# A change to a kernel

A Trainium2 kernel in Tile. Each change is traced through the code before it is run; then its result is given, and at the end why.

## The inputs

From the reference program:

~~~python
D_MODEL = 1024
BATCH = 1
SEQ = 1024
DEPTH = 1
CHUNK = 64
D_MIX = D_MODEL
HEAD_DIM = 64
SGU_WIDTH = D_MIX // 4
SGU_HEADS = SGU_WIDTH // HEAD_DIM
SGU_BLOCK = 128
S5_WIDTH = D_MIX // 4
S5_GROUP = 16
S5_N_GROUPS = S5_WIDTH // S5_GROUP
S5_STATE = 64
S5_DT_MIN = 0.001
S5_DT_MAX = 0.1
ATTN_WIDTH = D_MIX // 2
ATTN_HEADS = ATTN_WIDTH // HEAD_DIM
BAND_CHUNKS = 9
BAND = BAND_CHUNKS * CHUNK
MAX_REL = 256
IN_COLS = 2 * SGU_WIDTH + S5_WIDTH + 3 * ATTN_WIDTH
OUT_NORM_GROUP = 64
N_EXPERT_GROUPS = 4
EXPERTS_PER_GROUP = 4
N_EXPERTS = N_EXPERT_GROUPS * EXPERTS_PER_GROUP
TOP_K = 2
D_EXPERT = D_MODEL // 4
EPS = 1e-6
NEG_INF = -1e30
kernel_name = "hybrid_chunk_causal_parallel_heads_hmoe"
~~~

The reference program's inputs, by name, type and shape:

~~~text
x: float32 [1, 1024, 1024]
norm_mix: float32 [1, 1024]
w_in: float32 [1, 1024, 2304]
sgu_norm: float32 [1, 256]
sgu_w: float32 [1, 4, 128, 128]
sgu_b: float32 [1, 4, 128]
s5_lambda_re: float32 [1, 16, 64]
s5_lambda_im: float32 [1, 16, 64]
s5_log_dt: float32 [1, 16]
s5_b_re: float32 [1, 16, 64, 16]
s5_b_im: float32 [1, 16, 64, 16]
s5_c_re: float32 [1, 16, 16, 64]
s5_c_im: float32 [1, 16, 16, 64]
s5_d: float32 [1, 256]
s5_glu_w: float32 [1, 256, 256]
s5_glu_b: float32 [1, 256]
q_norm: float32 [1, 64]
k_norm: float32 [1, 64]
rel_bias: float32 [1, 8, 513]
out_norm: float32 [1, 1024]
w_out: float32 [1, 1024, 1024]
norm_ffn: float32 [1, 1024]
router_group_w: float32 [1, 1024, 4]
router_group_b: float32 [1, 4]
router_expert_w: float32 [1, 4, 1024, 4]
router_expert_b: float32 [1, 4, 4]
w_gate: float32 [1, 16, 1024, 256]
w_up: float32 [1, 16, 1024, 256]
w_down: float32 [1, 16, 256, 1024]
~~~

## The kernel

This version passes the check below. Parts that the changes do not touch are left out, as marked.

~~~python
import concourse.bass as bass
import concourse.tile as tile
from concourse import mybir
F32 = mybir.dt.float32
F32R = mybir.dt.float32r
BF = mybir.dt.bfloat16
I32 = mybir.dt.int32
AF = mybir.ActivationFunctionType
OP = mybir.AluOpType
AX = mybir.AxisListType
PSUM = bass.MemoryType.PSUM
DRAM = bass.MemoryType.DRAM
S = 1024
D = 1024
KD = 8
NT = 8
NH = 8
NG = 16
NE = 16
EPS = 1e-6
BIG = 1e30
MAGIC_I = 1597463007.0
RND = 12582912.0
SLOTS = 32
FARS = 9
FAR = {"z5_0", "z5_1", "kt", "vt", "y", "hg", "w1t", "w1", "cs", "cst", "zz", "f5", "w2", "tp5", "yT", "sg5", "sq5", "gluw", "x2", "h2", "rwd"}
def trunk(tc, A, dbg=None, upto="all"):
# ... lines 28 to 30 left out
    def enter(cm):
        stack.append(cm)
        return cm.__enter__()
    consts = enter(tc.tile_pool(name="consts", bufs=1))
    slots = enter(tc.tile_pool(name="slots", bufs=1))
    raws = enter(tc.tile_pool(name="raws", bufs=4))
    small = enter(tc.tile_pool(name="small", bufs=4))
    work = enter(tc.tile_pool(name="work", bufs=2))
    psum = enter(tc.tile_pool(name="psum", bufs=1, space=PSUM))
    dram = enter(tc.tile_pool(name="dram", bufs=1, space=DRAM))
    def const(name, shape, dt=F32):
        return consts.tile(shape, dt, name=name)
    def slot(name, shape, dt=F32):
        return slots.tile(shape, dt, name=name, tag="far" if name in FAR else "slot", bufs=FARS if name in FAR else SLOTS)
    def raw(name, shape):
        return raws.tile(shape, F32, name=name, tag="raw")
    def big(name, shape, dt=F32):
        return psum.tile(shape, dt, name=name, tag="big", bufs=3)
    def acc(name, shape, dt=F32):
        return psum.tile(shape, dt, name=name, tag="acc", bufs=2)
    def bc(ap, shape):
        return ap.to_broadcast(shape)
    def dump(name, view):
        if dbg is not None and name in dbg:
            sp.dma_start(dbg[name], view)
    side = []
    def tick(n=1):
        while n and side:
            try:
                next(side[0])
                n -= 1
            except StopIteration:
                side.pop(0)
    def f32(ap):
        return ap.bitcast(F32)
    def rsqrt(out, ss, n, mean):
        p = out.shape[0]
        h = small.tile([128, 16], F32, name="rq_h", tag="rq_h")
        a = small.tile([128, 16], F32, name="rq_a", tag="rq_a")
        y = small.tile([128, 16], F32, name="rq_y", tag="rq_y")
        h, a, y = h[:p, :n], a[:p, :n], y[:p, :n]
        dve.tensor_scalar(h, ss, mean, EPS, op0=OP.mult, op1=OP.add)
        dve.tensor_scalar(y.bitcast(I32), h.bitcast(I32), -0.5, MAGIC_I, op0=OP.mult, op1=OP.add)
        for it in range(3):
            dve.scalar_tensor_tensor(a, y, -0.5, h, op0=OP.mult, op1=OP.mult)
            dve.tensor_tensor(a, a, y, op=OP.mult)
            dve.scalar_tensor_tensor(out if it == 2 else y, a, 1.5, y, op0=OP.add, op1=OP.mult)
    def split(hi, lo, src, eng_lo=None):
        act.activation(hi, src, AF.Copy)
        (eng_lo or dve).tensor_tensor(lo, src, f32(hi), op=OP.subtract)
    def mm3(out, ah, al, bh, bl, first, last):
        pe.matmul(out, ah, bh, start=first, stop=False)
        pe.matmul(out, ah, bl, start=False, stop=False)
        pe.matmul(out, al, bh, start=False, stop=last)
    x = A["x"].rearrange("b s d -> (b s) d")
    xt = {}
    def load_x(tb):
        t = slot("xt", [128, D])
        sp.dma_start(t, x[tb * 128:(tb + 1) * 128, :])
        return t
    iot = const("iot", [128, 128], I32)
    pool.iota(iot, pattern=[[1, 128]], base=0, channel_multiplier=-1)
    ident = const("ident", [128, 128])
    dve.tensor_scalar(ident, iot, 0.0, None, op0=OP.is_equal)
    def junk():
        return work.tile([128, D], BF, name="junk", tag="w2")
    def bcast_row(name, src, n):
        t = slot(name, [128, n])
        act.dma_start(t, bass.AP(tensor=src.tensor, offset=src.offset, ap=[[0, 128], [1, n]]))
        return t
    gmix = bcast_row("gmix", A["norm_mix"], D)
    hT = [slot(f"hTh{k}", [128, S], F32R) for k in range(KD)]
    lT = [slot(f"hTl{k}", [128, S], F32R) for k in range(KD)]
    w_in = A["w_in"]
    def load_w(c0, n):
        his, los = [], []
        per = 1024 // n
        for r in range(KD // per):
            rw = raw("rw", [128, per, n])
            sp.dma_start(rw, w_in[r * per * 128:(r + 1) * per * 128, c0:c0 + n]
                         .rearrange("(k p) c -> p k c", p=128))
            h = slot("wh", [128, per, n], F32R)
            l = slot("wl", [128, per, n], F32R)
            split(h, l, rw)
            his += [h[:, i] for i in range(per)]
            los += [l[:, i] for i in range(per)]
        return his, los
    def proj(out, sel, w):
        his, los = w
        for k in range(KD):
            mm3(out, hT[k][:, sel], lT[k][:, sel], his[k], los[k], k == 0, k == KD - 1)
    gz = []
    def sgu_proj(tb):
        a = acc("pj", [128, 512])
        proj(a, slice(tb * 128, (tb + 1) * 128), W["sgu"])
        if tb % 2 == 0:
            gz.append(slot("gz", [128, 2, 512]))
        act.activation(gz[tb // 2][:, tb % 2], a, AF.Gelu_apprx_tanh)
    W = {}
    for pr in range(4):
        xs = [load_x(2 * pr), load_x(2 * pr + 1)]
        ss = small.tile([128, 2], F32, name="ssx")
        rs = small.tile([128, 2], F32, name="rsx")
# ... lines 134 to 137 left out
        for q in range(2):
            t = slot("xn", [128, D])
            dve.scalar_tensor_tensor(t, xs[q], rs[:, q:q + 1], gmix, op0=OP.mult, op1=OP.mult)
            xn.append(t)
        for kq in range(2):
            p = big("hTp", [128, 4, 256])
            for q in range(2):
                for k in range(4):
                    kk = 4 * kq + k
                    pe.transpose(p[:, k, q * 128:(q + 1) * 128], xn[q][:, kk * 128:(kk + 1) * 128], ident)
            for k in range(4):
                kk = 4 * kq + k
                sl = slice(pr * 256, (pr + 1) * 256)
                split(hT[kk][:, sl], lT[kk][:, sl], p[:, k])
        if pr == 0:
            W["sgu"] = load_w(0, 512)
# ... lines 154 to 161 left out
    wsh = slot("wsh", [128, 2, 4, 128], F32R)
    split(wsh[:, 0], wsh[:, 1], wsr[:, 0])
    oa = []
    def sgu():
        for tq in range(2):
            gq_ = gz[2 * tq:2 * tq + 2]
            sv = small.tile([128, 4], F32, name="sv")
            rv = small.tile([128, 4], F32, name="rv")
# ... lines 170 to 177 left out
            for t in range(4):
                dve.scalar_tensor_tensor(vn[:, t], gq_[t // 2][:, t % 2, 256:512], rv[:, t:t + 1], gsgu,
                                         op0=OP.mult, op1=OP.mult)
            split(vh, vl, vn)
            yield
            p = big("sgup", [128, 4, 4, 64])
            for h in range(4):
                hs = slice(h * 64, (h + 1) * 64)
                mm3(p[:, h], wsh[:, 0, h], wsh[:, 1, h], vh[:, :, hs], vl[:, :, hs], True, True)
            o = slot("oa", [128, 4, 256])
            for h in range(4):
                hs = slice(h * 64, (h + 1) * 64)
                for t in range(2):
                    dve.scalar_tensor_tensor(o[:, 2 * t:2 * t + 2, hs], p[:, h, 2 * t:2 * t + 2], sgb[:, h:h + 1],
# ... lines 192 to 198 left out
            so = small.tile([128, 16], F32, name="so")
            ro = small.tile([128, 16], F32, name="ro")
            dve.tensor_reduce(so, sq, axis=AX.X, op=OP.add)
            rsqrt(ro, so, 16, 1.0 / 64)
            dve.tensor_tensor(of, of, bc(ro[:, :, None], [128, 16, 64]), op=OP.mult)
            oa.append(o)
            yield
    side.append(sgu())
    W["s5"] = load_w(512, 256)
    z5 = [slot(f"z5_{i}", [128, 8, 8, 16]) for i in range(2)]
    for j in range(8):
        a = acc("pj", [128, 256])
        proj(a, slice(j, S, 8), W["s5"])
        for i in range(2):
            act.activation(z5[i][:, :, 7 - j, :], a[:, i * 128:(i + 1) * 128].rearrange("p (g h) -> p g h", g=8), AF.Copy)
# ... lines 214 to 263 left out
    SC = 6.283185
# ... lines 265 to 321 left out
    bx, by = bc_in[:, 0], bc_in[:, 1]
# ... lines 323 to 337 left out
    lagd = dram.tile([NG, 16, 15 * 16], F32, name="lagd")
# ... lines 339 to 344 left out
    dg = tmp([16, NG, 16], 16)
    dve.tensor_tensor(dg, bc(d5[:, :, None], [16, NG, 16]), bc(ident[0:16, None, 0:16], [16, NG, 16]), op=OP.mult)
    glub = const("glub", [128, 256])
    act.dma_start(glub, bass.AP(tensor=A["glu_b"].tensor, offset=A["glu_b"].offset, ap=[[0, 128], [1, 256]]))
    y5 = [slot(f"y5_{i}", [128, 8, 128]) for i in range(2)]
    u5 = [slot(f"u5_{i}", [128, 8, 128]) for i in range(2)]
    def s5():
        for h in range(2):
            p = big("s5u", [128, 8, 128])
            for g in range(8):
                pe.transpose(p[:, g, :], z5[h][:, g].rearrange("p j h -> p (j h)"), ident)
            act.activation(u5[h], p, AF.Copy)
        yield
        sh = [128, 4, 8, 16]
        for b in range(4):
# ... lines 360 to 365 left out
            for g in range(4):
                wg = t[:, 0, g].rearrange("p k h -> p (k h)")
                pe.matmul(p[:, 0, g, 0:16], wg, P3[:, g0 + g, :], start=True, stop=True)
                pe.transpose(p[:, 1, g, :], wg, ident)
            act.activation(lags[:, g0:g0 + 4, :], p[:, 0, :, 0:16], AF.Copy)
            w = slot("w1", [128, 2, 4, 128])
# ... lines 372 to 380 left out
            tt = slot("cst", [128, 2, 4, 8, 16])
            gs = slice(g0, g0 + 4)
            cA, sA = (bc(rot[:, q, gs, 0:8, None], sh) for q in range(2))
            cB, sB = (bc(rot[:, q, gs, None, 8:24], sh) for q in range(2))
# ... lines 385 to 406 left out
            yield
            w2 = slot("w2", [128, 2, 4, 8, 16])
            ar, ai = bc(akr[:, g0:g0 + 4, 1:9, None], sh), bc(aki[:, g0:g0 + 4, 1:9, None], sh)
            p3, p4 = bc(P3[:, g0:g0 + 4, None, :], sh), bc(P4[:, g0:g0 + 4, None, :], sh)
            dve.tensor_tensor(w2[:, 0], ar, p3, op=OP.mult)
            pool.tensor_tensor(w2[:, 1], ai, p4, op=OP.mult)
            dve.tensor_tensor(w2[:, 0], w2[:, 0], w2[:, 1], op=OP.add)
            dve.tensor_copy(w2[0:64, 1], w2[64:128, 0])
            dve.tensor_scalar(w2[64:128, 1], w2[0:64, 0], -1.0, None, op0=OP.mult)
            tp = slot("tp5", [128, 4, 128])
            for jr in range(8):
                sp.dma_start(tp[16 * jr:16 * jr + 16], bass.AP(tensor=lt.tensor, offset=lt.offset + g0 * 3840 + jr * 16,
                                                               ap=[[240, 16], [3840, 4], [1, 128]]))
            yield
            py = big("s5y", [128, 4, 8, 16])
            for g in range(4):
                o = py[:, g].rearrange("p i h -> p (i h)")
                for q in range(2):
                    pe.matmul(o, f[:, q, g, :], w2[:, q, g].rearrange("p i h -> p (i h)"), start=(q == 0), stop=False)
                pe.matmul(o, u5[b // 2][:, (g0 + g) % 8, :], tp[:, g, :], start=False, stop=True)
            yo = y5[b // 2][:, :, (b % 2) * 64:(b % 2) * 64 + 64].rearrange("p i (g h) -> p g i h", g=4)
            act.activation(yo, py, AF.Gelu_apprx_tanh)
            yield
        gluw = slot("gluw", [128, 2, 256])
        act.dma_start(gluw, A["glu_w"].rearrange("(k p) n -> p k n", p=128))
        for iq in range(2):
            p = big("yTp", [128, 4, 2, 128])
            for i in range(4):
                for h in range(2):
                    pe.transpose(p[:, i, h, :], y5[h][:, 4 * iq + i, :], ident)
            yT = slot("yT", [128, 4, 2, 128])
            act.activation(yT, p, AF.Copy)
            yield
            a = big("glu", [128, 4, 256])
            for i in range(4):
                for h in range(2):
                    pe.matmul(a[:, i, :], yT[:, i, h, :], gluw[:, h, :], start=(h == 0), stop=(h == 1))
            sg = slot("sg5", [128, 4, 256])
            dve.tensor_tensor(sg, a, bc(glub[:, None, :], [128, 4, 256]), op=OP.add)
            act.activation(sg, sg, AF.Sigmoid)
            for h in range(2):
                pool.tensor_tensor(y5[h][:, 4 * iq:4 * iq + 4, :], y5[h][:, 4 * iq:4 * iq + 4, :],
                                   sg[:, :, h * 128:(h + 1) * 128], op=OP.mult)
            yield
        if dbg is not None and "o_b" in dbg:
            for h in range(2):
                sp.dma_start(dbg["o_b"].rearrange("(c i) n -> c i n", i=8)[:, :, h * 128:(h + 1) * 128], y5[h])
        for h in range(2):
# ... lines 455 to 457 left out
            s5s = small.tile([128, 8, 2], F32, name="s5s")
            r5s = small.tile([128, 8, 2], F32, name="r5s")
# ... lines 460 to 462 left out
            yield
    side.append(s5())
    def qk_proj(name, w):
        out = []
        for tb in range(NT):
            a = acc("pj", [128, 512])
            proj(a, slice(tb * 128, (tb + 1) * 128), w)
            if tb % 2 == 0:
                out.append(slot(name, [128, 2, 512]))
                s16 = small.tile([128, 2, 8], F32, name="s16")
                r16 = small.tile([128, 2, 8], F32, name="r16")
            act.activation(out[-1][:, tb % 2], a, AF.Copy)
            sq = work.tile([128, 512], F32, name="sqk", tag="w2")
# ... lines 476 to 489 left out
    for tb in range(NT):
        a = acc("pj", [128, 512])
        proj(a, slice(tb * 128, (tb + 1) * 128), W["v"])
        if tb % 2 == 0:
            vt.append(slot("vt", [128, 2, 512]))
        act.activation(vt[-1][:, tb % 2], a, AF.Copy)
        tick()
# ... lines 497 to 502 left out
    bd = dram.tile([NH, 128, 767], F32, name="bd")
# ... lines 504 to 507 left out
    for h in range(NH):
# ... lines 509 to 512 left out
        pool.memset(t[64:128, 0:64], BIG)
        nbias.append(t)
    kh, kl, q2s, oc = {}, {}, {}, []
    def kq_T(i):
        pb = big("pkq", [128, 2, 4, 128])
        pk, pq = pb[:, 0], pb[:, 1]
        for p_ in range(4):
            pe.transpose(pk[:, p_], kt_[i // 2][:, i % 2, p_ * 128:(p_ + 1) * 128], ident)
        for p_ in range(4):
            pe.transpose(pq[:, p_], qt_[i // 2][:, i % 2, p_ * 128:(p_ + 1) * 128], ident)
        kp, ks = i // 2, slice((i % 2) * 128, (i % 2) * 128 + 128)
        if i % 2 == 0:
            for hq in range(2):
# ... lines 526 to 528 left out
        for r in range(2):
            rows, other = slice(64 * r, 64 * r + 64), slice(64 - 64 * r, 128 - 64 * r)
            act.activation(q2[rows, r:8:2], pq[rows], AF.Copy, scale=gq[rows])
            dve.scalar_tensor_tensor(q2[other, r:8:2], pq[rows], gq[rows], f32(q2[rows, r:8:2]),
# ... lines 533 to 541 left out
    def scores(i, h):
# ... lines 543 to 545 left out
        r = h % 2
        rows = slice(64 * r, 64 * r + 64)
        ps = big("ps", [128, 1024])
        for kp in range(j0 // 2, i // 2 + 1):
            c0, c1 = max(kp * 256, j0 * 128), min(kp * 256 + 256, (i + 1) * 128)
            o = ps[:, c0 - base:c1 - base]
            ks = slice(c0 - kp * 256, c1 - kp * 256)
            pe.matmul(o, q2s[i][:, h], kh[h // 4, kp][:, h % 4, ks], start=True, stop=False)
            pe.matmul(o, q2s[i][rows, h], kl[kp][rows, h // 2, ks], start=False, stop=True)
        off = j0 * 128 - base
        st = slot("st", [128, 640])
        mn = small.tile([128, 1], F32, name="mn")
# ... lines 558 to 562 left out
    def weighted(i, h, st, ps):
        j0 = max(0, i - 4)
        nb = i - j0 + 1
        hh, h4 = h // 4, h % 4
        pp = ps[:, 0:640].rearrange("p (b q) -> p b q", b=5)
        for b in range(nb):
            pe.transpose(pp[:, b], st[:, b * 128:(b + 1) * 128], ident)
        pt = slot("pt", [128, 5, 128])
        act.activation(pt[:, :nb], pp[:, :nb], AF.Copy)
        if h4 == 0:
            pos[0] = acc("po", [64, 4, 128])
        po = pos[0]
        for b in range(nb):
            tb = j0 + b
            pe.matmul(po[:, h4], vt[tb // 2][:, tb % 2, h * 64:h * 64 + 64], pt[:, b], start=(b == 0),
                      stop=(b == nb - 1))
        if h4 == 3:
            oT = work.tile([64, 4, 128], F32, name="ocT", tag="w2")
            act.activation(oT, po, AF.Copy)
            p2 = acc("po2", [128, 4, 64])
            for q in range(4):
                pe.transpose(p2[:, q], oT[:, q], ident[0:64, 0:64])
            rl = small.tile([128, 4], F32, name="rl")
            dve.reciprocal(rl, ols[i][:, 4 * hh:4 * hh + 4])
            dve.tensor_tensor(oc[i // 2][:, i % 2, hh * 256:hh * 256 + 256].rearrange("p (h c) -> p h c", c=64), p2,
                              bc(rl[:, :, None], [128, 4, 64]), op=OP.mult)
    kq_T(0)
    pend = []
    for i in range(NT):
        if i % 2 == 0:
            oc.append(slot("oc", [128, 2, 512]))
        ols[i] = small.tile([128, 8], F32, name="ol")
        for h in range(NH):
            pend.append((i, h) + scores(i, h))
            if len(pend) > 2:
                weighted(*pend.pop(0))
            if h == 4 and i + 1 < NT:
                kq_T(i + 1)
    while pend:
        weighted(*pend.pop(0))
    if dbg is not None and "o_c" in dbg:
        for q in range(4):
            sp.dma_start(dbg["o_c"].rearrange("(t p) c -> p t c", p=128)[:, 2 * q:2 * q + 2], oc[q])
    gffn = bcast_row("gffn", A["norm_ffn"], D)
    gout = const("gout", [128, 2, KD])
    act.dma_start(gout, A["gT"])
    wr = slot("wr", [128, KD, 20])
    act.dma_start(wr, A["w_router"].rearrange("(k p) n -> p k n", p=128))
    dve.tensor_tensor(wr, wr, bc(gout[:, 1, :, None], [128, KD, 20]), op=OP.mult)
    br = const("br", [128, 20])
    act.dma_start(br, bass.AP(tensor=A["b_router"].tensor, offset=A["b_router"].offset, ap=[[0, 128], [1, 20]]))
    woh, wol = [], []
    for k in range(KD):
        rw = raw("rwo", [128, D])
        sp.dma_start(rw, A["w_out"][k * 128:(k + 1) * 128, :])
# ... lines 618 to 620 left out
        dve.scalar_tensor_tensor(l, rw, gout[:, 0, k:k + 1], f32(h), op0=OP.mult, op1=OP.subtract)
        woh.append(h)
        wol.append(l)
    oTb = []
    for h in range(2):
        p = big("oTbp", [128, 8, 128])
        for i in range(8):
            pe.transpose(p[:, i, :], y5[h][:, i, :], ident)
        oh = slot(f"oTbh{h}", [128, S], F32R)
        ol = slot(f"oTbl{h}", [128, S], F32R)
        split(oh.rearrange("p (c i) -> p i c", i=8), ol.rearrange("p (c i) -> p i c", i=8), p)
        oTb.append((oh, ol))
    out = A["out"]
    h2d = dram.tile([S, D], F32, name="h2d")
    lg = const("lg", [128, NT, 20])
    def o_pre(tb):
        oct_ = oc[tb // 2][:, tb % 2]
        sq = work.tile([128, 512], F32, name="sqc", tag="w2")
        act.activation(sq, oct_, AF.Square)
        s8 = small.tile([128, 8], F32, name="s8")
        r8 = small.tile([128, 8], F32, name="r8")
# ... lines 642 to 646 left out
        for k in range(6):
            src = oa[tb // 4][:, tb % 4, k * 128:(k + 1) * 128] if k < 2 else oct_[:, (k - 2) * 128:(k - 1) * 128]
            pe.transpose(p[:, k], src, ident)
        oh = slot("oTh", [128, 6, 128], F32R)
        ol_ = slot("oTl", [128, 6, 128], F32R)
        split(oh, ol_, p)
        return oh, ol_
    def o_mm(tb, oh, ol_):
        xr = load_x(tb)
        x2 = slot("x2", [128, D])
        tsl = slice(tb * 128, (tb + 1) * 128)
        for nb in range(2):
            ns = slice(nb * 512, nb * 512 + 512)
            a = acc("pj", [128, 512])
            for k in range(KD):
                if k in (2, 3):
                    ah, al = oTb[k - 2][0][:, tsl], oTb[k - 2][1][:, tsl]
                else:
                    kk = k if k < 2 else k - 2
                    ah, al = oh[:, kk], ol_[:, kk]
                mm3(a, ah, al, woh[k][:, ns], wol[k][:, ns], k == 0, k == KD - 1)
            dve.tensor_tensor(x2[:, ns], a, xr[:, ns], op=OP.add)
        return x2
    def o_post(tb, x2):
        tsl = slice(tb * 128, (tb + 1) * 128)
        sp.dma_start(out[tsl, :], x2)
        if dbg is not None and "x2" in dbg:
            sp.dma_start(dbg["x2"][tsl, :], x2)
        p = big("x2p", [128, KD, 128])
        x2T = slot("x2T", [128, KD, 128])
        for q in range(2):
            for k in range(4 * q, 4 * q + 4):
                pe.transpose(p[:, k], x2[:, k * 128:(k + 1) * 128], ident)
            act.activation(x2T[:, 4 * q:4 * q + 4], p[:, 4 * q:4 * q + 4], AF.Copy)
        s1 = small.tile([128, 1], F32, name="s1")
        r1 = small.tile([128, 1], F32, name="r1")
        act.activation(junk(), x2, AF.Square, accum_out=s1)
        rsqrt(r1, s1, 1, 1.0 / D)
        a = big("lgp", [128, 512])
        for k in range(KD):
            pe.matmul(a[0:20, 0:128], wr[:, k], x2T[:, k], start=(k == 0), stop=(k == KD - 1))
        ls = small.tile([20, 128], F32, name="ls", bufs=2)
        dve.tensor_copy(ls, a[0:20, 0:128])
        pe.transpose(a[:, 256:276], ls, ident[0:20, 0:20])
        dve.scalar_tensor_tensor(lg[:, tb], a[:, 256:276], r1, br, op0=OP.mult, op1=OP.add)
        h2 = slot("h2", [128, D])
        dve.scalar_tensor_tensor(h2, x2, r1, gffn, op0=OP.mult, op1=OP.mult)
        sp.dma_start(h2d[tsl, :], h2)
    pre, post = o_pre(0), None
    for tb in range(NT):
        nxt = o_pre(tb + 1) if tb + 1 < NT else None
        x2 = o_mm(tb, *pre)
        if post:
            o_post(*post)
        pre, post = nxt, (tb, x2)
    o_post(*post)
    carve["t"], carve["o"] = slot("rtc", [128, 1024]), 0
    def rt(name, shape, dt=F32):
        n = 1
        for q in shape[1:]:
            n *= q
        if dt == F32 and n >= 32 and carve["o"] + n <= 1024:
            return tmp(shape)
        return consts.tile(shape, dt, name=name)
    gl, el = lg[:, :, 0:4], lg[:, :, 4:20].rearrange("p t (g e) -> p t g e", g=4)
    w4 = rt("w4", [128, 4])
    for j in range(4):
        pool.memset(w4[:, j:j + 1], float(4 - j))
    s3 = [128, NT, 4]
    w4b = bc(w4[:, None, :], s3)
    def first(oh, val, top, m):
        dve.tensor_tensor(oh, val, bc(top[:, :, None], s3), op=OP.is_equal)
        dve.tensor_tensor(oh, oh, w4b, op=OP.mult)
        dve.tensor_reduce(m, oh, axis=AX.X, op=OP.max)
        dve.tensor_tensor(oh, oh, bc(m[:, :, None], s3), op=OP.is_equal)
    m1 = rt("m1", [128, NT])
    gm = rt("gm", [128, NT])
    ohg = rt("ohg", s3)
    ge = rt("ge", s3)
    pg = rt("pg", [128, NT])
    dve.tensor_reduce(gm, gl, axis=AX.X, op=OP.max)
    first(ohg, gl, gm, m1)
    dve.tensor_tensor(ge, gl, bc(gm[:, :, None], s3), op=OP.subtract)
    act.activation(ge, ge, AF.Exp)
    dve.tensor_reduce(pg, ge, axis=AX.X, op=OP.add)
    dve.reciprocal(pg, pg)
    s4 = [128, NT, 4, 4]
    elm = rt("elm", s4)
    els = rt("els", s3)
    dve.tensor_tensor(elm, el, bc(ohg[:, :, :, None], s4), op=OP.mult)
    dve.tensor_tensor(elm[:, :, 0:2], elm[:, :, 0:2], elm[:, :, 2:4], op=OP.add)
    dve.tensor_tensor(els, elm[:, :, 0], elm[:, :, 1], op=OP.add)
    em1 = rt("em1", [128, NT])
    em2 = rt("em2", [128, NT])
    oh1 = rt("oh1", s3)
    oh2 = rt("oh2", s3)
    dve.tensor_reduce(em1, els, axis=AX.X, op=OP.max)
    first(oh1, els, em1, m1)
    dve.scalar_tensor_tensor(els, oh1, -BIG, els, op0=OP.mult, op1=OP.add)
    dve.tensor_reduce(em2, els, axis=AX.X, op=OP.max)
    first(oh2, els, em2, m1)
    w1 = rt("w1r", [128, NT])
    w2 = rt("w2r", [128, NT])
    dve.tensor_tensor(w2, em2, em1, op=OP.subtract)
    act.activation(w2, w2, AF.Exp)
    dve.tensor_scalar(w1, w2, 1.0, None, op0=OP.add)
    dve.reciprocal(w1, w1)
    dve.tensor_tensor(w1, w1, pg, op=OP.mult)
    dve.tensor_tensor(w2, w2, w1, op=OP.mult)
    sele = rt("sele", s3)
    gte = rt("gte", s3)
    dve.tensor_tensor(sele, oh1, oh2, op=OP.add)
    dve.tensor_tensor(oh1, oh1, bc(w1[:, :, None], s3), op=OP.mult)
    dve.tensor_tensor(oh2, oh2, bc(w2[:, :, None], s3), op=OP.mult)
    dve.tensor_tensor(gte, oh1, oh2, op=OP.add)
    sel = rt("sel", [128, NT, NE], BF)
    gat = rt("gat", [128, NT, NE])
    ohgb = bc(ohg[:, :, :, None], s4)
    dve.tensor_tensor(sel.rearrange("p t (g e) -> p t g e", g=4), bc(sele[:, :, None, :], s4), ohgb, op=OP.mult)
    dve.tensor_tensor(gat.rearrange("p t (g e) -> p t g e", g=4), bc(gte[:, :, None, :], s4), ohgb, op=OP.mult)
    meta = scr[:, 0:NT * NE * 3].bitcast(BF).rearrange("p (t e m) -> p t e m", t=NT, e=NE)
    tio = rt("tio", [128, NT])
    pool.iota(tio, pattern=[[128, NT]], base=0, channel_multiplier=0, allow_small_or_imprecise_dtypes=True)
    pio = rt("pio", [128, 1])
    pool.iota(pio, pattern=[[0, 1]], base=0, channel_multiplier=1, allow_small_or_imprecise_dtypes=True)
    s5_ = [128, NT, NE]
    pool.tensor_copy(meta[:, :, :, 0], bc(tio[:, :, None], s5_))
    pool.tensor_copy(meta[:, :, :, 1], bc(pio[:, None, :], s5_))
    gr = rt("gr", [128, NT, NE])
    tri = rt("tri", [128, 128], BF)
    dve.tensor_scalar(tri, iot, 0.0, None, op0=OP.is_gt)
    ones = rt("ones", [128, 128], BF)
    pool.memset(ones, 1.0)
    rkp = acc("rkp", [128, NT, NE])
    rkf = rkp.rearrange("p t e -> p (t e)")
    sf = sel.rearrange("p t e -> p (t e)")
    cnp = acc("cnp", [128, NE])
    pe.matmul(rkf, tri, sf, start=True, stop=False)
    for s_ in range(1, NT):
        pe.matmul(rkf[:, s_ * NE:], ones, sf[:, :(NT - s_) * NE], start=False, stop=(s_ == NT - 1))
    for t in range(NT):
        pe.matmul(cnp, ones, sel[:, t], start=(t == 0), stop=(t == NT - 1))
    tix = rt("tix", [128, NT])
    pool.iota(tix, pattern=[[128, NT]], base=0, channel_multiplier=1, allow_small_or_imprecise_dtypes=True)
    cnf = rt("cnf", [128, NE])
    dve.tensor_copy(cnf, cnp)
    rk = rt("rk", [128, NT, NE])
    dve.tensor_tensor(rk, bc(tix[:, :, None], s5_), bc(cnf[:, None, :], s5_), op=OP.add)
    dve.tensor_tensor(rk, rk, rkp, op=OP.subtract)
    dve.tensor_tensor(gr, rkp, rk, op=OP.subtract)
    dve.tensor_tensor(gr, gr, sel, op=OP.mult)
    dve.tensor_tensor(rk, rk, gr, op=OP.add)
    dve.tensor_copy(meta[:, :, :, 2], gat)
    dve.tensor_tensor(gr, gat, meta[:, :, :, 2], op=OP.subtract)
    dve.tensor_copy(meta[:, :, :, 3], gr)
    dve.tensor_tensor(gr, gr, meta[:, :, :, 3], op=OP.subtract)
    dve.tensor_copy(meta[:, :, :, 4], gr)
    cnt = rt("cnt", [128, NE], I32)
    dve.tensor_copy(cnt, cnf)
    sio = rt("sio", [128, 128])
    pool.iota(sio, pattern=[[1, 128]], base=0, channel_multiplier=0, allow_small_or_imprecise_dtypes=True)
    wg, wu, wd = A["w_gate"], A["w_up"], A["w_down"]
    def fetch_gu(e):
        rw = []
        for q in range(2):
            for w in (wg, wu):
                t = slot("rwg", [128, 4, 256]) if q else raw("rwg", [128, 4, 256])
                sp.dma_start(t, w[e].rearrange("(p k) c -> p k c", k=8)[:, 4 * q:4 * q + 4, :])
                rw.append(t)
        return rw
    def fetch_d(e):
        rd = []
        for r in range(2):
            t = slot("rwd", [128, D])
            sp.dma_start(t, wd[e, r * 128:(r + 1) * 128, :])
            rd.append(t)
        return rd
    LO = {1: pool, 3: pool, 6: pool}
    def prep_gu(rw):
        gh, gl_ = [], []
        n = 0
        for q in range(2):
            hl = [(slot("gh", [128, 2, 512], F32R), slot("gl", [128, 2, 512], F32R)) for r in range(2)]
            for m in range(2):
                for r in range(2):
                    cs_ = slice(m * 256, (m + 1) * 256)
                    split(hl[r][0][:, :, cs_], hl[r][1][:, :, cs_], rw[2 * q + m][:, 2 * r:2 * r + 2], LO.get(n))
                    n += 1
            for h, l in hl:
                gh += [h[:, 0], h[:, 1]]
                gl_ += [l[:, 0], l[:, 1]]
        return gh, gl_
    def prep_d(rd):
        dh, dl = [], []
        for t in rd:
            h = slot("dh", [128, D], F32R)
            l = slot("dl", [128, D], F32R)
            split(h, l, t)
            dh.append(h)
            dl.append(l)
        return dh, dl
    def tokens(e, rke):
        oh = work.tile([128, NT, 128], BF, name="ohs", tag="ohs")
        dve.tensor_tensor(oh, bc(sio[:, None, :], [128, NT, 128]), bc(rke, [128, NT, 128]), op=OP.is_equal)
        mp = acc("mp", [128, 5])
        for t in range(NT):
            pe.matmul(mp, oh[:, t], meta[:, t, e, 0:5], start=(t == 0), stop=(t == NT - 1))
        mt = small.tile([128, 8], F32, name="mt", bufs=5)
        dve.tensor_copy(mt[:, 0:5], mp)
        ix = small.tile([128, 1], I32, name="ix", bufs=5)
        dve.tensor_tensor(ix, mt[:, 0:1], mt[:, 1:2], op=OP.add)
        dve.tensor_tensor(mt[:, 6:7], mt[:, 2:3], mt[:, 3:4], op=OP.add)
        dve.tensor_tensor(mt[:, 6:7], mt[:, 6:7], mt[:, 4:5], op=OP.add)
        hg = slot("hg", [128, D])
        pool.indirect_dma_start(out=hg, out_offset=None, in_=h2d[:, :],
                                in_offset=bass.IndirectOffsetOnAxis(ap=ix[:, 0:1], axis=0))
        return mt, ix, hg
    def rows_T(hg):
        p = big("hgp", [128, KD, 128])
        th_ = slot("hgh", [128, KD, 128], F32R)
        tl_ = slot("hgl", [128, KD, 128], F32R)
        for q in range(2):
            ks = slice(4 * q, 4 * q + 4)
            for k in range(4 * q, 4 * q + 4):
                pe.transpose(p[:, k], hg[:, k:D:8], ident)
            split(th_[:, ks], tl_[:, ks], p[:, ks])
        return th_, tl_
    def gate_up(w, th_, tl_):
        a = acc("gup", [128, 512])
        for k in range(KD):
            mm3(a, th_[:, k], tl_[:, k], w[0][k], w[1][k], k == 0, k == KD - 1)
        return a
    def act_T(a, mt):
        sg = work.tile([128, 2, 256], F32, name="sg", tag="w2")
        act.activation(sg[:, 0], a[:, 0:256], AF.Silu)
        dve.scalar_tensor_tensor(sg[:, 1], a[:, 256:512], mt[:, 6:7], sg[:, 0], op0=OP.mult, op1=OP.mult)
        p2 = acc("hp", [128, 2, 128])
        for r in range(2):
            pe.transpose(p2[:, r], sg[:, 1, r * 128:(r + 1) * 128], ident)
        hh = work.tile([128, 2, 2, 128], F32R, name="hh", tag="hh")
        split(hh[:, 0], hh[:, 1], p2)
        return hh
    def down(w, hh, ix):
        py = big("yp", [128, 2, 512])
        y = slot("y", [128, D])
        for nb in range(2):
            ns = slice(nb * 512, nb * 512 + 512)
            for r in range(2):
                mm3(py[:, nb], hh[:, 0, r], hh[:, 1, r], w[2][r][:, ns], w[3][r][:, ns], r == 0, r == 1)
        act.activation(y[:, 0:512], py[:, 0], AF.Copy)
        dve.tensor_copy(y[:, 512:1024], py[:, 1])
        pool.indirect_dma_start(out=out[:, :], out_offset=bass.IndirectOffsetOnAxis(ap=ix[:, 0:1], axis=0),
                                in_=y, in_offset=None, compute_op=OP.add)
    def whole(w, tk, hT_=None):
        th_, tl_ = hT_ or rows_T(tk[2])
        down(w, act_T(gate_up(w, th_, tl_), tk[0]), tk[1])
    order = [4 * (i % 4) + i // 4 for i in range(NE)]
    re_ = {}
    def rank_from(e, k):
        t = small.tile([128, NT, 1], F32, name="re_", bufs=3)
        dve.tensor_scalar(t, rk[:, :, e:e + 1], -128.0 * k, None, op0=OP.add)
        return t
    W = {0: prep_gu(fetch_gu(order[0]))}
    Rd = {0: fetch_d(order[0])}
    R = {1: fetch_gu(order[1])}
    T0 = {0: tokens(order[0], rk[:, :, order[0]:order[0] + 1])}
    H0 = {0: rows_T(T0[0][2])}
    T0[1] = tokens(order[1], rk[:, :, order[1]:order[1] + 1])
    re_[0] = rank_from(order[0], 1)
    T1 = {0: tokens(order[0], re_[0])}
    for n, e in enumerate(order):
        more = n + 1 < NE
        W[n] += prep_d(Rd.pop(n))
        a = gate_up(W[n], *H0[n])
        if more:
            W[n + 1] = prep_gu(R.pop(n + 1))
        hh = act_T(a, T0[n][0])
        if more:
            H0[n + 1] = rows_T(T0[n + 1][2])
            Rd[n + 1] = fetch_d(order[n + 1])
        if n + 2 < NE:
            R[n + 2] = fetch_gu(order[n + 2])
            e2 = order[n + 2]
            T0[n + 2] = tokens(e2, rk[:, :, e2:e2 + 1])
        if more:
            re_[n + 1] = rank_from(order[n + 1], 1)
            T1[n + 1] = tokens(order[n + 1], re_[n + 1])
        down(W[n], hh, T0[n][1])
        v = nc.values_load(cnt[0:1, e:e + 1], min_val=0, max_val=S)
        with tc.If(v > 128):
            whole(W[n], T1[n])
            with tc.If(v > 256):
                with tc.For_i(256, v, 128):
                    dve.tensor_scalar(re_[n], re_[n], -128.0, None, op0=OP.add)
                    whole(W[n], tokens(e, re_[n]))
        del W[n], T0[n], T1[n], H0[n]
    return stack
def layout(inputs):
    import numpy as np
    i = {k: np.asarray(v) for k, v in inputs.items()}
    f = np.ascontiguousarray
    o = {"x": i["x"], "norm_mix": i["norm_mix"][0], "w_in": i["w_in"][0]}
    lr, li = i["s5_lambda_re"][0].T, i["s5_lambda_im"][0].T
    o["lam2"] = np.stack([np.concatenate([lr, lr]), np.concatenate([li, li])], 1)
    br, bi = (i[n][0].transpose(1, 0, 2) for n in ("s5_b_re", "s5_b_im"))
    cr, ci = (i[n][0].transpose(2, 0, 1) for n in ("s5_c_re", "s5_c_im"))
    o["bc2"] = np.stack([np.concatenate(p) for p in ((br, bi), (bi, br), (cr, ci), (ci, cr))], 1)
    o["log_dt"] = i["s5_log_dt"][0]
    o["s5_dT"] = i["s5_d"][0].reshape(16, 16).T
    o["glu_w"] = i["s5_glu_w"][0]
    o["glu_b"] = i["s5_glu_b"][0]
    o["sgu_norm"] = i["sgu_norm"][0]
    o["sgu_bT"] = i["sgu_b"][0].T
    o["sgu_wT"] = i["sgu_w"][0].transpose(2, 0, 1)
    o["qk2"] = np.stack([np.concatenate([i[n][0]] * 2) for n in ("q_norm", "k_norm")], 1)
    o["norm_ffn"] = i["norm_ffn"][0]
    o["gT"] = np.stack([i[n][0].reshape(8, 128).T for n in ("out_norm", "norm_ffn")], 1)
    o["w_out"] = i["w_out"][0]
    o["w_router"] = np.concatenate([i["router_group_w"][0], i["router_expert_w"][0].transpose(1, 0, 2).reshape(D, 16)], 1)
    o["b_router"] = np.concatenate([i["router_group_b"][0], i["router_expert_b"][0].reshape(16)])
    for n in ("w_gate", "w_up", "w_down"):
        o[n] = i[n][0]
    rb = i["rel_bias"][0]
    o["relx"] = np.concatenate([np.repeat(rb[:, 512:], 639 - 255, axis=1), rb[:, 129:512][:, ::-1]], axis=1)
    return {k: f(v) for k, v in o.items()}
def kernel(**inputs):
    import concourse.bacc as bacc
    from concourse.bass_utils import run_bass_kernel_spmd
    nc = bacc.Bacc("TRN2", target_bir_lowering=False, num_devices=1)
    arrays, A = {}, {}
    for name, a in layout(inputs).items():
        arrays[f"in_{name}"] = a
        A[name] = nc.dram_tensor(f"in_{name}", a.shape, mybir.dt.from_np(a.dtype), kind="ExternalInput").ap()
    A["out"] = nc.dram_tensor("out_0", (S, D), F32, kind="ExternalOutput").ap()
    with tile.TileContext(nc) as tc:
        for cm in reversed(trunk(tc, A)):
            cm.__exit__(None, None, None)
    r = run_bass_kernel_spmd(nc, [arrays], core_ids=[0])
    return r.results[0]["out_0"].reshape(1, S, D)
~~~

## The check

Each version is built for the chip and then run in the instruction-level simulator with its race detector on. The run must end, and the outputs must be finite and agree with the reference within bounds. A version can fail by a data race, a semaphore race, a deadlock, NaN or inf, wrong values, a read of memory that it has not written, or a refusal by the build. The simulator fills memory that was never written with NaN and refuses most reads of bytes that still belong to an earlier tile. Tile gives a tile its slot at its first write; tiles of one tag take their slots in the order in which the code first writes them, while other ready work may be reordered; a deadlock over slots is found when the kernel is built. The race detector takes semaphore waits and drains, with what follows from them, as order. Queue order serves between TensorE's matmuls and transposes, except in the row-tile case below; on another engine it does not order a compute instruction's write after an earlier compute instruction's read, whatever the distance. It also counts as data races, when nothing orders them, two engines on one PSUM bank and 32-partition quadrant, reads included; two matmuls from different row tiles of one tiling mode into one bank and quadrant; and two Pool instructions in which different Q7 cores both read or both write the same 16 partitions, the cores being counted from each operand's start partition. A wait on an engine's compute instruction covers its earlier compute instructions. Most reads of SBUF or PSUM bytes last written under another tensor's name are refused, padding included.

## Change 1, to the kernel above

~~~diff
--- before.py
+++ after.py
@@ -851,9 +851,9 @@
         mp = acc("mp", [128, 5])
         for t in range(NT):
             pe.matmul(mp, oh[:, t], meta[:, t, e, 0:5], start=(t == 0), stop=(t == NT - 1))
-        mt = small.tile([128, 8], F32, name="mt", bufs=5)
+        mt = small.tile([128, 8], F32, name="mt", bufs=7)
         dve.tensor_copy(mt[:, 0:5], mp)
-        ix = small.tile([128, 1], I32, name="ix", bufs=5)
+        ix = small.tile([128, 1], I32, name="ix", bufs=7)
         dve.tensor_tensor(ix, mt[:, 0:1], mt[:, 1:2], op=OP.add)
         dve.tensor_tensor(mt[:, 6:7], mt[:, 2:3], mt[:, 3:4], op=OP.add)
         dve.tensor_tensor(mt[:, 6:7], mt[:, 6:7], mt[:, 4:5], op=OP.add)
@@ -871,35 +871,38 @@
                 pe.transpose(p[:, k], hg[:, k:D:8], ident)
             split(th_[:, ks], tl_[:, ks], p[:, ks])
         return th_, tl_
-    def gate_up(w, th_, tl_):
-        a = acc("gup", [128, 512])
-        for k in range(KD):
-            mm3(a, th_[:, k], tl_[:, k], w[0][k], w[1][k], k == 0, k == KD - 1)
-        return a
-    def act_T(a, mt):
-        sg = work.tile([128, 2, 256], F32, name="sg", tag="w2")
-        act.activation(sg[:, 0], a[:, 0:256], AF.Silu)
-        dve.scalar_tensor_tensor(sg[:, 1], a[:, 256:512], mt[:, 6:7], sg[:, 0], op0=OP.mult, op1=OP.mult)
-        p2 = acc("hp", [128, 2, 128])
+    def gate_up(w, th_, tl_, mt):
+        hh = []
         for r in range(2):
-            pe.transpose(p2[:, r], sg[:, 1, r * 128:(r + 1) * 128], ident)
-        hh = work.tile([128, 2, 2, 128], F32R, name="hh", tag="hh")
-        split(hh[:, 0], hh[:, 1], p2)
+            a = acc("gup", [128, 2, 128])
+            for k in range(KD):
+                wk = [w[q][k].rearrange("p (m c) -> p m c", m=2)[:, :, r * 128:(r + 1) * 128] for q in range(2)]
+                mm3(a, th_[:, k], tl_[:, k], wk[0], wk[1], k == 0, k == KD - 1)
+            sg = work.tile([128, 2, 128], F32, name="sg", tag="w2")
+            act.activation(sg[:, 0], a[:, 0], AF.Silu)
+            dve.scalar_tensor_tensor(sg[:, 1], a[:, 1], mt[:, 6:7], sg[:, 0], op0=OP.mult, op1=OP.mult)
+            p2 = acc("hp", [128, 128])
+            pe.transpose(p2, sg[:, 1], ident)
+            h = work.tile([128, 2, 128], F32R, name="hh", tag="hh", bufs=4)
+            split(h[:, 0], h[:, 1], p2)
+            hh.append(h)
         return hh
-    def down(w, hh, ix):
+    def down(w, hh):
         py = big("yp", [128, 2, 512])
+        for r in range(2):
+            for nb in range(2):
+                ns = slice(nb * 512, nb * 512 + 512)
+                mm3(py[:, nb], hh[r][:, 0], hh[r][:, 1], w[2][r][:, ns], w[3][r][:, ns], r == 0, r == 1)
+        return py
+    def put(py, ix):
         y = slot("y", [128, D])
-        for nb in range(2):
-            ns = slice(nb * 512, nb * 512 + 512)
-            for r in range(2):
-                mm3(py[:, nb], hh[:, 0, r], hh[:, 1, r], w[2][r][:, ns], w[3][r][:, ns], r == 0, r == 1)
         act.activation(y[:, 0:512], py[:, 0], AF.Copy)
         dve.tensor_copy(y[:, 512:1024], py[:, 1])
         pool.indirect_dma_start(out=out[:, :], out_offset=bass.IndirectOffsetOnAxis(ap=ix[:, 0:1], axis=0),
                                 in_=y, in_offset=None, compute_op=OP.add)
-    def whole(w, tk, hT_=None):
-        th_, tl_ = hT_ or rows_T(tk[2])
-        down(w, act_T(gate_up(w, th_, tl_), tk[0]), tk[1])
+    def whole(w, tk):
+        th_, tl_ = rows_T(tk[2])
+        put(down(w, gate_up(w, th_, tl_, tk[0])), tk[1])
     order = [4 * (i % 4) + i // 4 for i in range(NE)]
     re_ = {}
     def rank_from(e, k):
@@ -914,15 +917,16 @@
     T0[1] = tokens(order[1], rk[:, :, order[1]:order[1] + 1])
     re_[0] = rank_from(order[0], 1)
     T1 = {0: tokens(order[0], re_[0])}
+    left = None
     for n, e in enumerate(order):
         more = n + 1 < NE
+        if left:
+            put(*left)
         W[n] += prep_d(Rd.pop(n))
-        a = gate_up(W[n], *H0[n])
-        if more:
-            W[n + 1] = prep_gu(R.pop(n + 1))
-        hh = act_T(a, T0[n][0])
+        hh = gate_up(W[n], *H0[n], T0[n][0])
         if more:
             H0[n + 1] = rows_T(T0[n + 1][2])
+            W[n + 1] = prep_gu(R.pop(n + 1))
             Rd[n + 1] = fetch_d(order[n + 1])
         if n + 2 < NE:
             R[n + 2] = fetch_gu(order[n + 2])
@@ -931,7 +935,7 @@
         if more:
             re_[n + 1] = rank_from(order[n + 1], 1)
             T1[n + 1] = tokens(order[n + 1], re_[n + 1])
-        down(W[n], hh, T0[n][1])
+        left = down(W[n], hh), T0[n][1]
         v = nc.values_load(cnt[0:1, e:e + 1], min_val=0, max_val=S)
         with tc.If(v > 128):
             whole(W[n], T1[n])
@@ -940,6 +944,7 @@
                     dve.tensor_scalar(re_[n], re_[n], -128.0, None, op0=OP.add)
                     whole(W[n], tokens(e, re_[n]))
         del W[n], T0[n], T1[n], H0[n]
+    put(*left)
     return stack
 def layout(inputs):
     import numpy as np
~~~

### Trace

1. Hunks in order.
- `tokens`: `mt` and `ix` go from 5 to 7 bufs in `small`.
- `gate_up` absorbs `act_T`. Per half r it uses `gup` [128,2,128] (tag acc), `sg` [128,2,128] (w2), `hp` [128,128] (acc) and `h` [128,2,128] F32R (hh, 4 bufs).
- `down` runs r outermost and returns the PSUM tile `py` (tag big). `put` holds the copies into `y` (tag far) and the accumulating DMA.
- `whole` loses `hT_`.
- Main loop: `left` carries `(py, ix)` into the next trip. `rows_T(n+1)` moves before `prep_gu(n+1)`. A last `put(*left)` follows the loop.

2. Are the weight columns right? `prep_gu` places m=0 (`wg`) in columns 0:256 and m=1 (`wu`) in 256:512 of each [128,512] entry. `W[n]` is (gh, gl, dh, dl), so `w[q][k]` for q=0,1 gives the high and low parts. `rearrange("p (m c) -> p m c", m=2)[:, :, r*128:(r+1)*128]` gives [128,2,128] with steps 256 and 1. For r=1 that is gate columns 128:256 and up columns 384:512. `a[:, 0]` is therefore gate and `a[:, 1]` up, for hidden rows r*128 onward. `w[2][r]` holds `wd` rows r*128 onward, so the contraction matches. `vh[:, :, hs]` in `sgu` is likewise a 3-D moving operand; 256 output columns fit one bank.

3. Are the accumulation flags safe? In `gate_up`, `start` comes only at k=0, over the whole 1 KiB region of its own tile, and the other 23 matmuls add. In `down` the order is (r0,nb0), (r0,nb1), (r1,nb0), (r1,nb1), with two groups open at once. `py[:, nb]` is 512 fp32 = 2 KiB, one bank for each nb. The Trainium skill's PSUM page says a first matmul clears bits only in the bank it writes, over the quadrants written. The nb=1 start therefore leaves the r=0 sum of nb=0 intact.

4. Can the two acc slots lock? First half: `gup0` in slot A, `hp0` in slot B. `gup1` needs A, which is free once `scalar_tensor_tensor(sg[:, 1], a[:, 1], ...)` has read it; that needs only the Silu output and `mt`. `hp1` needs B, free after the split of `hp0`. After that `mp` tiles take the same two slots. Every release depends on earlier work only. ACT reads `a[:, 0]` and DVE reads `a[:, 1]` in one bank, but DVE also reads `sg[:, 0]`, which ACT writes, so they are ordered. The split's lo subtract reads the hi that ACT wrote, which orders those two on `p2`.

5. Are w2 and hh sufficient? Each `sg` is written in full: index 0 by ACT, index 1 by DVE. It dies at its transpose; two slots serve. `h` is 1 KiB per partition times 4, against 2 KiB times 2 before: no growth. At trip n, `h0` and `h1` die at `down(n)`, which precedes the If. The If body takes two more; the inner loop can reuse freed ones.

6. Does holding `py` across the conditional exhaust the three big slots? Trip 0: `hgp(1)` takes one and frees it after its splits, then `yp(0)` takes one and holds it until trip 1's `put`. Inside the If, `whole` takes `hgp` and `yp`. `hgp` is freed by the two splits before `down`, and this `yp` is drained inside `whole` by its own `put`. Demand is `left` plus two, that is three. In the For body the pair repeats, again with the earlier pair released.

7. Would a strict rotation still lock? In rotation, the inner `hgp` could be handed `yp(0)`'s slot, whose reader lies after the If. Slots come from a free pool, and the code needs that: `hT_`, `y5` and `oa` hold slots of tag `slot` while hundreds of short-lived tiles pass through the other slots. The held slot is therefore skipped. On trip 1, `put(*left)` precedes `rows_T(2)`, so `py` is gone before the next main-path big tile. At trip 15 no `rows_T` is issued, and the closing `put` drains the last `py`.

8. Are 7 `ix` slots sufficient? At the If of trip n the live ones are T0[n] (held by `left`), T1[n], T0[n+1], T0[n+2] and T1[n+1]: five. The inner loop's `tokens` adds one, six at most. T0[n].ix is released by `put` at the start of trip n+1, before T0[n+3] is written. `mt` of T0[n] dies in `gate_up`. Growth in `small` is four tiny tiles; no space sum is warranted.

9. Does tag `slot` (32) hold with `rows_T` moved? During `prep_gu(n+1)`: W[n] 8 gu + 4 d = 12, H0[n] 2, H0[n+1] 2, two `rwg` of R[n+1], 8 new: 26, plus `rtc` 27. H0[n] ends with `gate_up(n)`; R[n+1]'s `rwg` end with the splits before R[n+2] brings two. In the If: 12 + 8 + 2 + 2 + 1 = 25, plus two for `rows_T`, 27. `scr`'s backing lies in lines left out; even one or two more slots fit. The `raw` tag needs two per fetch, and R[n+1] is consumed before R[n+2] is fetched, as before.

10. Does tag `far` (9) hold? At the start of trip n+1: two `rwd`, `hg` of T0[n+2] and T1[n+1], then `y`: five. Inside the If of trip n: T1[n], T0[n+2], T1[n+1] and two `rwd` give five, plus a `y` and the loop's `hg`: seven.

11. Are the accumulates into `out` still ordered and right? The skill's DMA page warns that an accumulate beside another access of the same bytes loses writes, and that indices must be unique within one DMA. `put(left)` now follows the If's accumulates of the same expert. All go through `out[:, :]`, a tensor whose accesses Tile tracks, so each waits on the previous completion. `rk` gives unselected tokens distinct ranks beyond the count (`tix + cnf - rkp`), so each block names distinct rows, with gate zero for the rest. Only the order of the accumulating DMAs changes.

12. Do names and lifetimes hold? `del T0[n]` removes the dictionary entry, while `left` keeps the same `ix`. `whole` is called with two arguments everywhere. `put` fills `y` columns 0:512 and 512:1024 before the DMA reads it; ACT and DVE read different banks of `py`. H0[n+1] needs T0[n+1], made before the loop for n=0 and by trip n-1 afterwards.

13. `mt[:, 6:7]` is the per-partition gate: for `gate_up(n)` it comes from T0[n], in `whole` from T1[n] or the new tokens. Column 6 is written in `tokens`, so no unwritten column is read.

14. Weighing: no fault emerged. The riskiest new access is `put` reading a PSUM tile written before a conditional that itself takes big tiles. It closes by `bufs=3` for tag big, with `whole` draining its own `yp` by `put`, and by seven `ix` slots. What remains is how the scheduler treats a slot held over the If, where free-pool allocation speaks for it. The forecast is that the version passes.

Verdict before the run: it passes the check (chance of passing: 86 in 100).

### Result

The version deadlocked.

~~~text
DeadlockException: Deadlock detected!
Tile re__6468 (needed by I-6469, InstTensorScalarPtr from kernel.py::910) is waiting for a slot of tag 're_' (without tag= or offset=, a tile's tag is its name) of pool 'small' (bufs=3); all of that tag's slots are held by re__5423, re__5592, re__6030.
Tile rwg_6439 (needed by I-6440, InstDMACopy from kernel.py::814) is waiting for a slot of tag 'raw' of pool 'raws' (bufs=4); all of that tag's slots are held by rwg_5563, rwg_5565, rwg_6001, rwg_6003.
Tile hgp_5643 (needed by I-5642, BassTileConditionalBlock from kernel.py::940) is waiting for a slot of tag 'big' of pool 'psum' (bufs=3); only 1 of that tag's slots is held (by yp_5615), but this control-flow block can't start until as many are free as its body uses.
If the tiles on a line above must be live at the same time, raise bufs= for their tag or give some of them another tag.
  line 986, in kernel: with tile.TileContext(nc) as tc:
~~~

## Trying a fix

The message's third line is the root: the block at line 940, `with tc.If(v > 128):`, cannot start while `yp_5615` holds one of three `big` slots. Its body writes four such tiles, `hgp` and `yp` in `whole`, then again in the loop, so it likely reserves all three. Step 6 counted three but added `left` to the body's peak of two. `yp_5615` is freed only by the copies in the next trip's `put`, whose `y` of tag `far` is first written after the body's `y`, hence behind the block. The `re_` and `rwg` waits follow from that. `left = down(W[n], hh), T0[n][1]` set it off. A repair can drain `py` before the If. A fourth `big` slot would exceed PSUM: three of two banks and two `acc` banks fill all eight.

~~~diff
--- before.py
+++ after.py
@@ -918,9 +918,6 @@
     re_[0] = rank_from(order[0], 1)
     T1 = {0: tokens(order[0], re_[0])}
-    left = None
     for n, e in enumerate(order):
         more = n + 1 < NE
-        if left:
-            put(*left)
         W[n] += prep_d(Rd.pop(n))
         hh = gate_up(W[n], *H0[n], T0[n][0])
@@ -936,5 +933,5 @@
             re_[n + 1] = rank_from(order[n + 1], 1)
             T1[n + 1] = tokens(order[n + 1], re_[n + 1])
-        left = down(W[n], hh), T0[n][1]
+        put(down(W[n], hh), T0[n][1])
         v = nc.values_load(cnt[0:1, e:e + 1], min_val=0, max_val=S)
         with tc.If(v > 128):
@@ -945,5 +942,4 @@
                     whole(W[n], tokens(e, re_[n]))
         del W[n], T0[n], T1[n], H0[n]
-    put(*left)
     return stack
 def layout(inputs):
~~~

No `big` tile now outlives the point before the If, so the block finds three free slots, as in the passing kernel. The split halves, the r-outer `down` and the earlier `rows_T` stay. A second hidden fault is the risk: the body writes four `hh` tiles, but `h0` and `h1` end at `down`, so four are free. Tag `slot` peaks at 27 plus likely one for `scr`, under 32. A pass is expected. Chance of passing: 88 in 100.

The patched version passed the check.

The pass confirms that draining `yp` before the If removes the deadlock; it tests no hunk alone, and the version was not run on a chip. The patch cures the fault and gives up the deferred `put`. Untested: copying before the If and deferring only the accumulating DMA. "Tag `slot` peaks at 27" is low: in the If, 25 plus four from two `rows_T` is 29. Its "likely one for `scr`" guesses at left-out lines.

## Why change 1 failed

The deciding rule is the message's own: the block "can't start until as many are free as its body uses". With two of three `big` slots free it did not start. No count is printed, but two free slots were too few, so the block wanted all three.

Before the change, `down` held the copies into `y` itself and so drained its PSUM tile ahead of the conditional, and the block found every `big` slot free.

On a chip. The build stops while the instructions are being ordered, so no program exists and nothing reaches a chip.

The trace in hindsight. Step 6 released the body's tiles one by one, as if the conditional took slots as straight-line code does. The `If` is scheduled as a unit and wants its slots free before it starts.

Step 7 argued about rotation against a free pool, which does not matter here: the block never started. It also noted that the reader of `yp` lies "after the If" without asking whether that reader could run first. Step 11 went no further than the order of the DMAs into `out`; the order of first writes of `y` closes the cycle.

Step 10's seven is low by the same rule: five tiles outside plus the body's two `y` and one `hg` make eight, which still fits nine. Step 9's 27 for the `If` is low in the same way, though 29 is within 32. Step 5's "two more" is four `hh` tiles, which need all four slots; they are free once `down(n)` has read `h0` and `h1`. Step 14 named the right access but closed it with `bufs=3`.

To carry over. When a change keeps a tile live across a `tc.If` whose body uses no tile of its tag from outside, count every tile of its tag that the whole body uses, nested loop included and up to the tag's `bufs`, as needed free before the block starts; the patched version has the same four tiles on three slots, with none held. Then check whether the reader that frees the held tile can run before the block, given the order of first writes of its output's tag.
